# A change to a kernel

A Trainium2 kernel in Tile for eight cores. Each change is traced through the code before it is run; then its result is given, and at the end why.

## The inputs

From the reference program:

~~~python
D_MODEL = 1024
BATCH = 1
SEQ = 256
DEPTH = 2
CHUNK = 64
Q_BLOCK = 128
MLA_HEADS = 8
MLA_Q_LORA = 384
MLA_KV_LORA = 256
MLA_NOPE_DIM = 64
MLA_ROPE_DIM = 32
MLA_V_DIM = 64
ROPE_THETA = 10000.0
SWA_Q_HEADS = 8
SWA_KV_HEADS = 2
SWA_HEAD_DIM = 64
SWA_WINDOW = 128
SWA_WINDOW_CHUNKS = SWA_WINDOW // CHUNK
DENSE_FF = 2816
N_EXPERTS = 8
TOP_K = 2
EXPERT_FF = 3584
N_DENSE = (DEPTH + 1) // 2
N_MOE = DEPTH // 2
N_BRANCHES = 2
RMS_EPS = 1e-6
NEG_INF = -1e30
IN_SIZES = (
    MLA_Q_LORA,
    MLA_KV_LORA,
    MLA_ROPE_DIM,
    SWA_Q_HEADS * SWA_HEAD_DIM,
    SWA_KV_HEADS * SWA_HEAD_DIM,
    SWA_KV_HEADS * SWA_HEAD_DIM,
    N_BRANCHES * D_MODEL,
)
IN_COLS = sum(IN_SIZES)
IN_OFFSETS = [int(v) for v in np.cumsum(IN_SIZES)[:-1]]
kernel_name = "hybrid_mla_swa_sink_moe_streaming"
_drawn_inputs = setup_float32
def setup_float32(seed: int = 0) -> dict:
    key = jax.random.key(0)
    ks = jax.random.split(key, 32)
    f32 = jnp.float32
    def nrm(k, shape, fan_in):
        return jax.random.normal(k, shape, f32) * (fan_in ** -0.5)
    def gain(k, shape):
        return 1.0 + 0.1 * jax.random.normal(k, shape, f32)
    return {
        "x": jax.random.normal(ks[0], (BATCH, SEQ, D_MODEL), f32),
        "g_attn_norm": gain(ks[1], (DEPTH, D_MODEL)),
        "w_in": nrm(ks[2], (DEPTH, D_MODEL, IN_COLS), D_MODEL),
        "b_gate": 0.1 * jax.random.normal(ks[3], (DEPTH, N_BRANCHES * D_MODEL), f32),
        "g_q_norm": gain(ks[4], (DEPTH, MLA_Q_LORA)),
        "w_q_up": nrm(ks[5], (DEPTH, MLA_Q_LORA, MLA_HEADS * (MLA_NOPE_DIM + MLA_ROPE_DIM)), MLA_Q_LORA),
        "g_kv_norm": gain(ks[6], (DEPTH, MLA_KV_LORA)),
        "w_kv_up": nrm(ks[7], (DEPTH, MLA_KV_LORA, MLA_HEADS * (MLA_NOPE_DIM + MLA_V_DIM)), MLA_KV_LORA),
        "sinks": jax.random.normal(ks[8], (DEPTH, SWA_Q_HEADS), f32),
        "w_br_mla": nrm(ks[9], (DEPTH, MLA_HEADS * MLA_V_DIM, D_MODEL), MLA_HEADS * MLA_V_DIM),
        "w_br_swa": nrm(ks[10], (DEPTH, SWA_Q_HEADS * SWA_HEAD_DIM, D_MODEL), SWA_Q_HEADS * SWA_HEAD_DIM),
        "w_out": nrm(ks[11], (DEPTH, D_MODEL, D_MODEL), D_MODEL),
        "g_ffn_norm": gain(ks[12], (DEPTH, D_MODEL)),
        "dense_w_gate": nrm(ks[13], (N_DENSE, D_MODEL, DENSE_FF), D_MODEL),
        "dense_w_up": nrm(ks[14], (N_DENSE, D_MODEL, DENSE_FF), D_MODEL),
        "dense_w_down": nrm(ks[15], (N_DENSE, DENSE_FF, D_MODEL), DENSE_FF),
        "w_router": nrm(ks[16], (N_MOE, D_MODEL, N_EXPERTS), D_MODEL),
        "moe_w_gate": nrm(ks[17], (N_MOE, N_EXPERTS, D_MODEL, EXPERT_FF), D_MODEL),
        "moe_w_up": nrm(ks[18], (N_MOE, N_EXPERTS, D_MODEL, EXPERT_FF), D_MODEL),
        "moe_w_down": nrm(ks[19], (N_MOE, N_EXPERTS, EXPERT_FF, D_MODEL), EXPERT_FF),
        "g_final": gain(ks[20], (D_MODEL,)),
    }
def setup_float32(seed=0):
    import zlib
    import numpy as np
    out = dict(_drawn_inputs(seed))
    spreads = {}
    factors = {'g_q_norm': 3.485, 'sinks': 2.873}
    for name, (base, spread) in spreads.items():
        noise = np.random.default_rng([zlib.crc32(name.encode()), seed]).standard_normal(out[name].shape)
        drawn = base * np.exp(spread * noise) if base else spread * noise
        out[name] = __import__('jax').numpy.asarray(drawn.astype(out[name].dtype))
    for name, factor in factors.items():
        out[name] = (out[name] * factor).astype(out[name].dtype)
    return out
def setup_inputs():
    return {k: jnp.asarray(v).astype(jnp.bfloat16) for k, v in setup_float32(0).items()}
~~~

## The kernel

This version passes the check below.

~~~python
import numpy as np
import ml_dtypes
from contextlib import ExitStack
import concourse.bass as bass
from concourse import mybir
F32 = mybir.dt.float32
BF = mybir.dt.bfloat16
U32 = mybir.dt.uint32
I32 = mybir.dt.int32
ALU = mybir.AluOpType
ACTF = mybir.ActivationFunctionType
AX = mybir.AxisListType
GR = [list(range(8))]
MESH = ("core_a", "core_b", "hbm")
EPS = 1e-6
C = 96
D = 1024
LN_EXP, SILU = 6, 18
RELEASE = (7, 3, 4, 6, 11, 6, 3, 8, 3, 4, 4, 99)
def input_shard_spec():
    return {
        "w_q_up": (None, None, MESH),
        "w_kv_up": (None, None, MESH),
        "g_q_norm": (None, MESH),
        "g_kv_norm": (None, MESH),
        "w_br_mla": (None, None, MESH),
        "w_br_swa": (None, None, MESH),
        "w_out": (None, None, MESH),
        "g_ffn_norm": (None, MESH),
        "sinks": (None, MESH),
        "w_router": (None, MESH, None),
        "dense_w_gate": (None, None, MESH),
        "dense_w_up": (None, None, MESH),
        "dense_w_down": (None, MESH, None),
        "moe_w_gate": (None, MESH, None, None),
        "moe_w_up": (None, MESH, None, None),
        "moe_w_down": (None, MESH, None, None),
    }
def _consts():
    p = np.arange(128)
    cb = np.zeros((128, 864), np.float32)
    cb[:, 0:128] = np.eye(128)
    cb[:, 128:256] = (p[:, None] <= p[None, :])
    for j in range(32):
        cb[96 + (j + 16) % 32, 256 + j] = 1.0
    for i in range(2):
        for t in range(16):
            cb[t::16, 288 + 32 * i + 16 * i + t] = 1.0
    ch = p // 64
    diag = np.where(ch[None, :] <= ch[:, None], 0.0, -1e30)
    cb[:, 352:480] = diag
    cb[:, 608:736] = diag
    cb[:, 736:864] = p[None, :] + 1
    cf = np.zeros((64, 512), np.float32)
    inv = 1.0 / (10000.0 ** (np.arange(0, 32, 2, dtype=np.float32) / 32))
    ang = np.arange(256, dtype=np.float32)[:, None] * inv[None, :]
    cos = np.concatenate([np.cos(ang).T, np.cos(ang).T], 0)
    sin = np.concatenate([-np.sin(ang).T, np.sin(ang).T], 0)
    cf[0:32, 0:256] = cos
    cf[32:64, 0:256] = sin
    cf[32:64, 256:512] = 2 * cos
    cf[0:32, 256:512] = 2 * sin
    pc = np.zeros((8, 128, 385), np.float32)
    for h in range(8):
        slope = np.float32(2.0 ** (-8.0 * (h + 1.0) / 8))
        for b, (qb, kb) in enumerate(((0, 0), (1, 0), (1, 1))):
            q = qb * 128 + p[:, None]
            k = kb * 128 + p[None, :]
            ok = (k // 64 <= q // 64) & (k // 64 >= q // 64 - 1)
            pc[h, :, b * 128:(b + 1) * 128] = np.where(ok, -slope * np.abs(q - k), -1e30)
        pc[h, :, 384] = h
    return cb.astype(ml_dtypes.bfloat16), cf, pc
def kernel(tc, ins, outs):
    nc = tc.nc
    out = outs[0]
    V, S, T, G = nc.vector, nc.scalar, nc.tensor, nc.gpsimd
    cb_np, cf_np, pc_np = _consts()
    cb_d = nc.inline_tensor(cb_np, name="constb")
    cf_d = nc.inline_tensor(cf_np, name="constf")
    pc_d = nc.inline_tensor(pc_np, name="constp")
    def table(n):
        S.add_instruction(mybir.InstLoadActFuncSet(act_func_set_id=n, name=nc.get_next_instruction_name(), ins=[], outs=[]))
    es = ExitStack()
    cpool = es.enter_context(tc.sbuf_pool(name="cpool", bufs=1))
    wpool = es.enter_context(tc.sbuf_pool(name="wpool", bufs=1))
    mpool = es.enter_context(tc.sbuf_pool(name="mpool", bufs=5))
    apool = es.enter_context(tc.sbuf_pool(name="apool", bufs=1))
    psum = es.enter_context(tc.psum_pool(name="psum", bufs=7))
    wpsum = es.enter_context(tc.psum_pool(name="wpsum", bufs=1))
    es.enter_context(tc.manual_schedule(engines={mybir.EngineType.PE, mybir.EngineType.Activation, mybir.EngineType.DVE, mybir.EngineType.SP}))
    def bank(name, dt=F32):
        return psum.tile([128, 512 if dt == F32 else 1024], dt, name=name, tag="bank")
    NB = {32: 24, 64: 6, 256: 7, 512: 10, 1024: 11, 2048: 3, 4096: 7}
    def act(shape, dt, name):
        n = int(np.prod(shape[1:])) * (2 if dt == BF else 4)
        c = next(x for x in sorted(NB) if n <= x)
        return apool.tile(shape, dt, name=name, tag=f"t{c}", bufs=NB[c])
    xtok = act([128, 2, D], BF, "xtok")
    nc.sync.dma_start(out=xtok[:, 0, :], in_=ins["x"][0, 0:128])
    nc.scalar.dma_start(out=xtok[:, 1, :], in_=ins["x"][0, 128:256])
    pid = nc.sync.partition_id()
    gpid = nc.gpsimd.partition_id()
    cb = cpool.tile([128, 864], BF, name="cb")
    nc.scalar.dma_start(out=cb[:], in_=cb_d[:, :])
    ident, upper, perm, sel = cb[:, 0:128], cb[:, 128:256], cb[:, 256:288], cb[:, 288:352]
    mlamask, iot = cb[:, 352:736], cb[:, 736:864]
    grow = cpool.tile([16, 128], BF, name="grow")
    nc.scalar.dma_start(out=grow[:], in_=ins["g_attn_norm"][:, :].rearrange("l (k p) -> (l k) p", p=128))
    glat = cpool.tile([128, 2], BF, name="glat")
    G.dma_start(out=glat[0:48, :], in_=ins["g_q_norm"][:, :].rearrange("l p -> p l"))
    G.dma_start(out=glat[64:96, :], in_=ins["g_kv_norm"][:, :].rearrange("l p -> p l"))
    pc = cpool.tile([128, 385], F32, name="pc")
    ecol = pc[:, 384:385]
    cf = cpool.tile([128, 512], F32, name="cf")
    qrope, krope = cf[:, 0:256], cf[:, 256:512]
    bg = cpool.tile([128, 2, 2], BF, name="bg")
    gff = cpool.tile([128, 2], BF, name="gff")
    snk = cpool.tile([128, 2], BF, name="snk")
    gfin = cpool.tile([32, D], BF, name="gfin")
    wr = cpool.tile([128, 8], BF, name="wr")
    G.dma_start(out=snk[:], in_=ins["sinks"][:, :].rearrange("l o -> (l o)").partition_broadcast(128))
    G.dma_start(out=gff[:], in_=ins["g_ffn_norm"][:, :].rearrange("l p -> p l"))
    table(LN_EXP)
    epsc = cpool.tile([128, 5], F32, name="epsc")
    for i_, N_ in enumerate((D, 384, 256)):
        V.memset(epsc[:, i_:i_ + 1], N_ * EPS)
    V.memset(epsc[:, 3:4], float(np.log(16.0)))
    V.memset(epsc[:, 4:5], float(np.log(32.0)))
    ones = cpool.tile([128, 128], BF, name="ones")
    V.memset(ones[:], 1.0)
    wsrc = cpool.tile([128, 256], BF, name="wsrc")
    V.memset(wsrc[:], 0.5)
    wps = wpsum.tile([128, 512], F32, name="wps")
    def warm(n):
        for _ in range(n):
            T.matmul(wps[:, 0:256], lhsT=wsrc[:, 0:128], rhs=wsrc[:], start=True, stop=True, skip_group_check=True)
    glf = cpool.tile([128, 2], F32, name="glf")
    V.memset(glf[:], 1.0)
    tokn = cpool.tile([1, 32], F32, name="tokn")
    W = []
    pending = []
    def wload(dst, src):
        pending.append((dst, src))
    def pump(n, after=None):
        for _ in range(min(n, len(pending))):
            dst, src = pending.pop(0)
            one = nc.sync.dma_start(out=dst, in_=src)
            if after is not None:
                tc.add_manual_dep(one.ins, after.ins.name, mybir.DependencyInfo(mybir.DependencyClass.Sync, mybir.DependencyReason.DATA), reason="behind the exchange")
    def load_attn(l):
        w = {}
        wi = ins["w_in"]
        w["L"] = wpool.tile([128, 8, 128], BF, name=f"wL{l}", tag="wL")
        w["QK"] = wpool.tile([128, 8, 128], BF, name=f"wQK{l}", tag="wQK")
        w["V"] = wpool.tile([128, 8, 64], BF, name=f"wV{l}", tag="wV")
        w["GT"] = wpool.tile([128, 8, 2, 128], BF, name=f"wGT{l}", tag="wGT")
        w["Q"] = wpool.tile([48, 8, 128], BF, name=f"wQ{l}", tag="wQ")
        w["KV"] = wpool.tile([96, 8, 128], BF, name=f"wKV{l}", tag="wKV")
        w["BM"] = wpool.tile([64, 8, 128], BF, name=f"wBM{l}", tag="wBM")
        w["BS"] = wpool.tile([64, 8, 128], BF, name=f"wBS{l}", tag="wBS")
        w["O"] = wpool.tile([128, 8, 128], BF, name=f"wO{l}", tag="wO")
        def cols(dst, off, n):
            wload(dst, wi[l, :, bass.ds(off, n)].rearrange("(k p) n -> p k n", p=128))
        if l == 0:
            V.memset(w["L"][:, :, 48:64], 0.0)
        cols(w["L"][:, :, 0:48], pid * 48, 48)
        cols(w["L"][:, :, 64:96], pid * 32 + 384, 32)
        cols(w["L"][:, :, 96:128], 640, 32)
        kvh = (pid // 4) * 64
        cols(w["QK"][:, :, 0:64], pid * 64 + 672, 64)
        cols(w["QK"][:, :, 64:128], kvh + 1184, 64)
        cols(w["V"][:], kvh + 1312, 64)
        if l == 0:
            wload(pc[:], pc_d[bass.ds(pid, 1)].rearrange("o p n -> (o p) n"))
            wload(cf[64:128], cf_d[:, :])
        wload(w["Q"][:, :, 0:96], ins["w_q_up"][l].rearrange("(r p) n -> p r n", p=48))
        wload(w["KV"][64:96], ins["w_kv_up"][l].rearrange("(r p) n -> p r n", p=32))
        cols(w["GT"][:, :, 1, :], pid * 128 + 2464, 128)
        cols(w["GT"][:, :, 0, :], pid * 128 + 1440, 128)
        wload(w["BS"][:], ins["w_br_swa"][l].rearrange("(r p) n -> p r n", p=64))
        wload(w["BM"][:], ins["w_br_mla"][l].rearrange("(r p) n -> p r n", p=64))
        wload(w["O"][:], ins["w_out"][l].rearrange("(k p) n -> p k n", p=128))
        W.append(w)
    load_attn(0)
    wdg = mpool.tile([128, 8, 352], BF, name="wdg", tag="mg")
    wdu = mpool.tile([128, 8, 352], BF, name="wdu", tag="mu")
    wdd = mpool.tile([128, 3, D], BF, name="wdd", tag="md")
    for h in range(2):
        wload(wdg[:, 4 * h:4 * h + 4, :], ins["dense_w_gate"][0, 512 * h:512 * h + 512].rearrange("(k p) n -> p k n", p=128))
        wload(wdu[:, 4 * h:4 * h + 4, :], ins["dense_w_up"][0, 512 * h:512 * h + 512].rearrange("(k p) n -> p k n", p=128))
    wload(wdd[:, 0:2, :], ins["dense_w_down"][0, 0:256].rearrange("(k p) n -> p k n", p=128))
    wload(wdd[0:96, 2, :], ins["dense_w_down"][0, 256:352])
    load_attn(1)
    MG, MU, MD = [], [], []
    for j in range(7):
        g = mpool.tile([128, 8, 512], BF, name="mg", tag="mg")
        u = mpool.tile([128, 8, 512], BF, name="mu", tag="mu")
        d = mpool.tile([128, 4, D], BF, name="md", tag="md")
        for h in range(4):
            wload(g[:, 2 * h:2 * h + 2, :], ins["moe_w_gate"][0, 0, 256 * h:256 * h + 256, 512 * j:512 * j + 512].rearrange("(k p) n -> p k n", p=128))
            wload(u[:, 2 * h:2 * h + 2, :], ins["moe_w_up"][0, 0, 256 * h:256 * h + 256, 512 * j:512 * j + 512].rearrange("(k p) n -> p k n", p=128))
        for h in range(4):
            wload(d[:, h, :], ins["moe_w_down"][0, 0, 512 * j + 128 * h:512 * j + 128 * h + 128, :])
        MG.append(g)
        MU.append(u)
        MD.append(d)
    pump(10)
    xs = act([128, 2, 128], BF, "xs")
    G.dma_start(out=bg[:, 0, :], in_=ins["b_gate"][0].rearrange("(b n) -> n b", b=2)[bass.ds(gpid * 128, 128), :])
    G.dma_start(out=bg[:, 1, :], in_=ins["b_gate"][1].rearrange("(b n) -> n b", b=2)[bass.ds(gpid * 128, 128), :])
    nstream = [0]
    nrel = [0]
    def bcast(dst, src, pattern, kind="repeat", mark=None):
        nstream[0] += 1
        n = nstream[0]
        with tc.collective(replica_groups=GR, shared_outs=[dst], sems=1, stream=f"s{n}") as cc:
            (r,) = cc.sems
            inc = cc.remote_dma_broadcast_einops(dst, src, remote_sem=r, **{kind: pattern})
            if mark is not None:
                one = G.tensor_copy(tokn[:, n:n + 1], mark)
                pump(RELEASE[nrel[0]], one)
                nrel[0] += 1
            cc.wait_inc(r, inc, acquire=[dst])
    warm(20)
    ssx = act([128, 2], F32, "ssx")
    rx = act([128, 2], F32, "rx")
    xn = act([128, 2, D], BF, "xn")
    gat = cpool.tile([128, 16], F32, name="gat")
    pgr = bank("pgr", BF)
    pt = [bank("pt", BF) for _ in range(2)]
    jnk = act([128, D], BF, "jnk")
    jnk2 = act([128, D], BF, "jnk")
    S.activation(jnk[:], xtok[:, 0, :], ACTF.Square, accum_out=ssx[:, 0:1])
    V.tensor_tensor_reduce(jnk2[:], xtok[:, 1, :], xtok[:, 1, :], 1.0, 0.0, ALU.mult, ALU.add, ssx[:, 1:2])
    for i in range(2):
        lnx = act([128, 1], F32, "lnx")
        S.activation(lnx[:], ssx[:, i:i + 1], ACTF.Ln, bias=epsc[:, 0:1])
        S.activation(rx[:, i:i + 1], lnx[:], ACTF.Exp, scale=-0.5)
        V.tensor_scalar(xn[:, i, :], xtok[:, i, :], rx[:, i:i + 1], 32.0, op0=ALU.mult, op1=ALU.mult)
    T.transpose(pgr[:, 0:16], grow[:], ident[0:16, 0:16])
    V.tensor_copy(gat[:], pgr[:, 0:16])
    V.tensor_copy(glf[0:48, :], glat[0:48, :])
    V.tensor_copy(glf[64:96, :], glat[64:96, :])
    warm(5)
    XT = act([128, 8, 256], BF, "XT")
    for i in range(2):
        for k in range(8):
            T.transpose(pt[k // 4][:, 256 * (k % 4) + 128 * i:256 * (k % 4) + 128 * i + 128], xn[:, i, 128 * k:128 * k + 128], ident)
    for k in range(8):
        src = pt[k // 4][:, 256 * (k % 4):256 * (k % 4) + 256]
        if k < 4:
            S.activation(XT[:, k, :], src, ACTF.Copy, scale=gat[:, k:k + 1])
        else:
            V.tensor_scalar(XT[:, k, :], src, gat[:, k:k + 1], None, op0=ALU.mult)
    def rsq(ps, i, shape, name, lift=None):
        ln = act(shape, F32, name + "ln")
        S.activation(ln[:], ps, ACTF.Ln, bias=epsc[0:shape[0], i:i + 1])
        t = act(shape, F32, name)
        if lift is None:
            S.activation(t[:], ln[:], ACTF.Exp, scale=-0.5)
        else:
            S.activation(t[:], ln[:], ACTF.Exp, scale=-0.5, bias=lift)
        return t
    class Soft:
        def scores(self, ps, rows, bias, scale):
            sc = self.sc = act([128, 384], F32, "sc")
            if rows is None:
                V.scalar_tensor_tensor(sc[:], ps, scale, bias, op0=ALU.mult, op1=ALU.add)
            else:
                V.scalar_tensor_tensor(sc[:, 0:128], ps[:, 0:128], rows[:, 0:1], bias[:, 0:128], op0=ALU.mult, op1=ALU.add)
                V.scalar_tensor_tensor(sc[:, 128:384], ps[:, 128:384], rows[:, 1:2], bias[:, 128:384], op0=ALU.mult, op1=ALU.add)
        def top(self, sink):
            self.sink = sink
            m = act([128, 2], F32, "mx")
            nm = self.nm = act([128, 2], F32, "nm")
            V.tensor_reduce(m[:, 0:1], self.sc[:, 0:128], axis=AX.X, op=ALU.max)
            V.tensor_reduce(m[:, 1:2], self.sc[:, 128:384], axis=AX.X, op=ALU.max)
            if sink is not None:
                V.tensor_scalar(nm[:], m[:], sink, -1.0, op0=ALU.max, op1=ALU.mult)
            else:
                V.tensor_scalar(nm[:], m[:], -1.0, None, op0=ALU.mult)
        def exps(self):
            p = self.p = act([128, 384], BF, "p")
            den = self.den = act([128, 2], F32, "den")
            nm, sc = self.nm, self.sc
            S.activation(p[:, 0:128], sc[:, 0:128], ACTF.Exp, bias=nm[:, 0:1], accum_out=den[:, 0:1])
            S.activation(p[:, 128:384], sc[:, 128:384], ACTF.Exp, bias=nm[:, 1:2], accum_out=den[:, 1:2])
            if self.sink is not None:
                self.es = act([128, 2], F32, "es")
                S.activation(self.es[:], nm[:], ACTF.Exp, bias=self.sink)
        def norm(self):
            if self.sink is not None:
                V.tensor_tensor(self.den[:], self.den[:], self.es[:], ALU.add)
            rec = act([128, 2], F32, "rec")
            V.reciprocal(rec[:], self.den[:])
            pn = self.pn = act([128, 384], BF, "pn")
            V.tensor_scalar(pn[:, 0:128], self.p[:, 0:128], rec[:, 0:1], None, op0=ALU.mult)
            V.tensor_scalar(pn[:, 128:384], self.p[:, 128:384], rec[:, 1:2], None, op0=ALU.mult)
        def turn(self):
            pt = bank("ppt", BF)
            for b in range(3):
                T.transpose(pt[:, 128 * b:128 * b + 128], self.pn[:, 128 * b:128 * b + 128], ident)
            self.pT = act([128, 384], BF, "pT")
            V.tensor_copy(self.pT[:], pt[:, 0:384])
        def values(self, vt):
            po = bank("po")
            T.matmul(po[0:64, 0:256], lhsT=vt[:, 0, :], rhs=self.pT[:, 0:256], start=True, stop=False, skip_group_check=True)
            T.matmul(po[0:64, 128:256], lhsT=vt[:, 1, :], rhs=self.pT[:, 256:384], start=False, stop=True, skip_group_check=True)
            o = act([64, 256], BF, "o")
            S.copy(o[:], po[0:64, 0:256])
            O = act([64, 8, 256], BF, "O")
            bcast(O[:], o[:], "R p f -> S p R f", mark=o[0:1, 0:1])
            return O
    def attn(l, rhs, res):
        w = W[l]
        def proj(wt, name, m=128):
            ps = bank(name)
            for k in range(8):
                T.matmul(ps[0:m, 0:256], lhsT=wt(k), rhs=rhs(k), start=(k == 0), stop=(k == 7))
            return ps
        psL = proj(lambda k: w["L"][:, k, :], "psL")
        L = act([128, 256], BF, "L")
        V.tensor_scalar(L[:], psL[:, 0:256], glf[:, l:l + 1], None, op0=ALU.mult)
        LAT = act([96, 8, 256], BF, "LAT")
        bcast(LAT[:], L[0:96, :], "R p f -> S p R f")
        lsq = act([96, 256], BF, "lsq")
        S.activation(lsq[:], psL[0:96, 0:256], ACTF.Square)
        psQK = proj(lambda k: w["QK"][:, k, :], "psQK")
        ps1 = bank("ps1")
        T.matmul(ps1[0:1, 0:256], lhsT=ones[0:48, 0:1], rhs=lsq[0:48, :], start=True, stop=True)
        T.matmul(ps1[0:1, 256:512], lhsT=ones[64:96, 0:1], rhs=lsq[64:96, :], start=True, stop=True)
        qT = act([64, 256], BF, "qT")
        kT = act([64, 256], BF, "kT")
        S.copy(qT[:], psQK[0:64, 0:256])
        S.copy(kT[:], psQK[64:128, 0:256])
        s2 = act([1, 512], BF, "s2")
        S.copy(s2[:], ps1[0:1, :])
        SS = cpool.tile([8, 512], BF, name=f"SS{l}")
        bcast(SS[:], s2[:], "R p f -> S (R p) f", mark=s2[:, 0:1])
        psP = bank("psP")
        T.matmul(psP[64:96, 0:256], lhsT=perm[96:128, :], rhs=L[96:128, :], start=True, stop=True)
        psV = proj(lambda k: w["V"][:, k, :], "psV", 64)
        psS = bank("psS")
        T.matmul(psS[:, 0:128], lhsT=qT[:, 0:128], rhs=kT[:, 0:128], start=True, stop=True)
        T.matmul(psS[:, 128:384], lhsT=qT[:, 128:256], rhs=kT[:, 0:256], start=True, stop=True)
        vT = act([64, 256], BF, "vT")
        S.copy(vT[:], psV[0:64, 0:256])
        if l == 0:
            dup_rope(0)
        KT = act([96, 256], BF, "KT")
        kr1 = act([96, 256], F32, "kr1")
        kr2 = act([96, 256], F32, "kr2")
        if l == 0:
            V.tensor_copy(snkf[:], snk[:])
            V.tensor_copy(gfff[:], gff[:])
        V.tensor_tensor(kr2[64:96, :], psP[64:96, 0:256], krope[64:96, :], ALU.mult)
        V.tensor_tensor(kr1[64:96, :], L[96:128, :], krope[96:128, :], ALU.mult)
        V.tensor_tensor(KT[64:96, :], kr1[64:96, :], kr2[64:96, :], ALU.add)
        sw = Soft()
        sw.scores(psS[:, 0:384], None, pc[:, 0:384], 0.125)
        sw.top(snkf[:, l:l + 1])
        psQ = bank("psQ")
        for r in range(8):
            T.matmul(psQ[:, 0:256], lhsT=w["Q"][:, r, :], rhs=LAT[0:48, r, :], start=(r == 0), stop=(r == 7))
        pvt = bank("pvt", BF)
        for i in range(2):
            T.transpose(pvt[:, 64 * i:64 * i + 64], vT[:, 128 * i:128 * i + 128], ident[0:64, 0:64])
        vt = act([128, 2, 64], BF, "vt")
        S.copy(vt[:], pvt[:, 0:128].rearrange("p (i d) -> p i d", i=2))
        psK = bank("psK")
        for r in range(8):
            T.matmul(psK[0:64, 0:256], lhsT=w["KV"][64:96, r, 0:64], rhs=LAT[64:96, r, :], start=(r == 0), stop=(r == 7))
        QT = act([96, 256], BF, "QT")
        S.copy(QT[0:64, :], psQ[0:64, 0:256])
        psR = bank("psR")
        T.matmul(psR[0:64, 0:256], lhsT=ones[0:8, 0:64], rhs=SS[:, 256:512], start=True, stop=True)
        for i in range(2):
            for j in range(2):
                T.matmul(psR[:, 256 + 2 * j + i:257 + 2 * j + i], lhsT=SS[:, 256 * j + 128 * i:256 * j + 128 * i + 128], rhs=ones[0:8, 0:1], start=True, stop=True)
        psVm = bank("psVm")
        for i in range(2):
            for r in range(8):
                T.matmul(psVm[:, 64 * i:64 * i + 64], lhsT=LAT[64:96, r, 128 * i:128 * i + 128], rhs=w["KV"][64:96, r, 64:128], start=(r == 0), stop=(r == 7))
        sw.exps()
        rkv = rsq(psR[0:64, 0:256], 2, [64, 256], "rkv")
        rqc = rsq(psR[:, 256:258], 1, [128, 2], "rqc")
        rkc = rsq(psR[:, 258:260], 2, [128, 2], "rkc", lift=epsc[:, 3:4])
        qr1 = act([96, 256], F32, "qr1")
        qr2 = act([96, 256], F32, "qr2")
        V.tensor_tensor(qr1[64:96, :], psQ[64:96, 0:256], qrope[64:96, :], ALU.mult)
        V.tensor_tensor(qr2[64:96, :], psQ[96:128, 0:256], qrope[96:128, :], ALU.mult)
        V.tensor_tensor(QT[64:96, :], qr1[64:96, :], qr2[64:96, :], ALU.add)
        sw.norm()
        V.scalar_tensor_tensor(KT[0:64, :], psK[0:64, 0:256], 32.0, rkv[:], op0=ALU.mult, op1=ALU.mult)
        warm(2)
        sw.turn()
        psS2 = bank("psS2")
        T.matmul(psS2[:, 0:128], lhsT=QT[:, 0:128], rhs=KT[:, 0:128], start=True, stop=True)
        T.matmul(psS2[:, 128:384], lhsT=QT[:, 128:256], rhs=KT[:, 0:256], start=True, stop=True)
        psG1 = proj(lambda k: w["GT"][:, k, 1, :], "psG")
        vm = act([128, 2, 64], BF, "vm")
        for i in range(2):
            S.activation(vm[:, i, :], psVm[:, 64 * i:64 * i + 64], ACTF.Copy, scale=rkc[:, i:i + 1])
        ml = Soft()
        ml.scores(psS2[:, 0:384], rqc, mlamask, None)
        OS = sw.values(vt)
        ml.top(None)
        ml.exps()
        if l == 0:
            V.tensor_copy(bgf[:], bg[:])
        z1 = act([128, 256], F32, "gz")
        V.tensor_scalar(z1[:], psG1[:, 0:256], bgf[:, l, 1:2], -40.0, op0=ALU.add, op1=ALU.max)
        psG0 = proj(lambda k: w["GT"][:, k, 0, :], "psG")
        z0 = act([128, 256], F32, "gz")
        warm(2)
        def sigmoid(z, name):
            e = act([128, 256], F32, "ge")
            S.activation(e[:], z[:], ACTF.Exp, scale=-1.0)
            S.activation(e[:], e[:], ACTF.Ln, bias=1.0)
            g = act([128, 256], F32, name)
            S.activation(g[:], e[:], ACTF.Exp, scale=-1.0)
            return g
        g1 = sigmoid(z1, "g1")
        ml.norm()
        ml.turn()
        V.tensor_scalar(z0[:], psG0[:, 0:256], bgf[:, l, 0:1], -40.0, op0=ALU.add, op1=ALU.max)
        OM = ml.values(vm)
        g0 = sigmoid(z0, "g0")
        xres = res()
        psB = bank("psB")
        for r in range(8):
            T.matmul(psB[:, 0:256], lhsT=w["BS"][:, r, :], rhs=OS[:, r, :], start=(r == 0), stop=(r == 7))
        ms = act([128, 256], F32, "ms")
        V.tensor_tensor(ms[:], g1[:], psB[:, 0:256], ALU.mult)
        warm(7)
        psB2 = bank("psB2")
        for r in range(8):
            T.matmul(psB2[:, 0:256], lhsT=w["BM"][:, r, :], rhs=OM[:, r, :], start=(r == 0), stop=(r == 7))
        mm = act([128, 256], F32, "mm")
        V.tensor_tensor(mm[:], g0[:], psB2[:, 0:256], ALU.mult)
        mg = act([128, 256], BF, "mgd")
        V.tensor_tensor(mg[:], mm[:], ms[:], ALU.add)
        MGt = act([128, 8, 256], BF, "MGt")
        bcast(MGt[:], mg[:], "R p f -> S p R f", mark=mg[0:1, 0:1])
        warm(18)
        psY = bank("psY")
        for r in range(8):
            T.matmul(psY[:, 0:256], lhsT=w["O"][:, r, :], rhs=MGt[:, r, :], start=(r == 0), stop=(r == 7))
        xnew = act([128, 256], F32, "xnew")
        V.tensor_tensor(xnew[:], psY[:, 0:256], xres, ALU.add)
        return xnew
    def dup_rope(l):
        w = W[l]
        S.copy(w["Q"][:, :, 96:112], w["Q"][:, :, 80:96])
        S.copy(w["Q"][:, :, 112:128], w["Q"][:, :, 64:80])
    bgf = cpool.tile([128, 2, 2], F32, name="bgf")
    snkf = cpool.tile([128, 2], F32, name="snkf")
    gfff = cpool.tile([128, 2], F32, name="gfff")
    G.dma_start(out=xs[:], in_=ins["x"][0, :, bass.ds(gpid * 128, 128)].rearrange("(i p) d -> p i d", p=128))
    def first_res():
        pxs = bank("pxs", BF)
        for i in range(2):
            T.transpose(pxs[:, 128 * i:128 * i + 128], xs[:, i, :], ident)
        xres = act([128, 256], F32, "xres")
        S.copy(xres[:], pxs[:, 0:256])
        return xres[:]
    x1 = attn(0, lambda k: XT[:, k, :], first_res)
    xg = act([128, 256], BF, "xg")
    V.tensor_scalar(xg[:], x1[:], gfff[:, 0:1], None, op0=ALU.mult)
    XT1 = act([128, 8, 256], BF, "XT1")
    bcast(XT1[:], xg[:], "R p f -> S p R f")
    sq = act([128, 256], BF, "sq")
    S.activation(sq[:], x1[:], ACTF.Square)
    ps = bank("ps1")
    T.matmul(ps[0:1, 0:256], lhsT=ones[:, 0:1], rhs=sq[:], start=True, stop=True)
    s1 = act([1, 256], BF, "s1")
    S.copy(s1[:], ps[0:1, 0:256])
    SSx = cpool.tile([8, 256], BF, name="SSx")
    bcast(SSx[:], s1[:], "R p f -> S (R p) f", mark=s1[:, 0:1])
    x1T = cpool.tile([128, 8, 32], F32, name="x1T")
    x1d = act([128, 8, 32], F32, "x1d")
    S.copy(x1d[:], x1[:].rearrange("p (s t) -> p s t", s=8))
    bcast(x1T[:], x1d[:], "R p S f -> S p R f", kind="rearrange")
    warm(12)
    pb = bank("pb")
    T.matmul(pb[:, 0:256], lhsT=ones[0:8, :], rhs=SSx[:], start=True, stop=True)
    rb1 = rsq(pb[:, 0:256], 0, [128, 256], "rb1")
    G.dma_start(out=wr[:], in_=ins["w_router"][0])
    G.dma_start(out=gfin[:], in_=ins["g_final"][:].partition_broadcast(32))
    hs = act([128, 3, 256], BF, "hs")
    MS = (128, 128, 96)
    zs, us, es_ = {}, {}, {}
    def dense_in(f, q):
        m = MS[f]
        pg = bank("pg")
        wt = (wdg, wdu)[q]
        for k in range(8):
            T.matmul(pg[0:m, 0:256], lhsT=wt[:, k, 128 * f:128 * f + m], rhs=XT1[:, k, :], start=(k == 0), stop=(k == 7))
        z = act([128, 256], F32, "zz")
        V.scalar_tensor_tensor(z[0:m], pg[0:m, 0:256], 32.0, rb1[0:m], op0=ALU.mult, op1=ALU.mult)
        if q == 0:
            e = act([128, 256], F32, "ze")
            S.activation(e[0:m], z[0:m], ACTF.Exp, scale=-1.0)
            zs[f], es_[f] = z, e
        else:
            V.tensor_tensor(z[0:m], z[0:m], zs[f][0:m], ALU.mult)
            us[f] = z
    def dense_gate(f):
        m, e = MS[f], es_[f]
        V.tensor_scalar(e[0:m], e[0:m], 1e18, None, op0=ALU.min)
        S.activation(e[0:m], e[0:m], ACTF.Ln, bias=1.0)
        S.activation(e[0:m], e[0:m], ACTF.Exp, scale=-1.0)
    def dense_out(f):
        m = MS[f]
        V.tensor_tensor(hs[0:m, f, :], us[f][0:m], es_[f][0:m], ALU.mult)
    def dense_down(f):
        m = MS[f]
        for j in range(8):
            T.matmul(pds[j // 2][:, 256 * (j % 2):256 * (j % 2) + 256], lhsT=wdd[0:m, f, 128 * j:128 * j + 128], rhs=hs[0:m, f, :], start=(f == 0 and j % 2 == 0), stop=(f == 2), skip_group_check=True)
    dense_in(0, 0)
    dense_gate(0)
    dense_in(0, 1)
    dense_in(1, 0)
    dense_out(0)
    dense_gate(1)
    dense_in(1, 1)
    dense_in(2, 0)
    dense_out(1)
    dense_gate(2)
    dense_in(2, 1)
    pds = [bank("pd") for _ in range(4)]
    dense_down(0)
    dense_out(2)
    dense_down(1)
    dense_down(2)
    dup_rope(1)
    Y = act([128, 8, 8, 32], BF, "Y")
    for jj in range(4):
        for q in range(2):
            dst = Y[:, :, 2 * jj + q, :]
            src = pds[jj][:, 256 * q:256 * q + 256].rearrange("p (s t) -> p s t", s=8)
            if q == 0:
                S.copy(dst, src)
            else:
                V.tensor_copy(dst, src)
    YR = act([128, 8, 256], BF, "YR")
    bcast(YR[:], Y[:].rearrange("p s k t -> p s (k t)"), "R p S f -> S p R f", kind="rearrange", mark=Y[0:1, 0, 7, 0:1])
    warm(18)
    psX = bank("psX")
    for r in range(8):
        T.matmul(psX[:, 0:256], lhsT=ident, rhs=YR[:, r, :], start=(r == 0), stop=(r == 7))
    x2T = act([128, 8, 32], F32, "x2T")
    V.tensor_tensor(x2T[:], psX[:, 0:256].rearrange("p (k t) -> p k t", k=8), x1T[:], ALU.add)
    sq2 = act([128, 8, 32], BF, "sq2")
    S.activation(sq2[:], x2T[:], ACTF.Square)
    psq = bank("psq")
    for k in range(8):
        T.matmul(psq[:, 0:32], lhsT=ones[:], rhs=sq2[:, k, :], start=(k == 0), stop=(k == 7))
    xg2 = act([128, 8, 32], F32, "xg2")
    V.tensor_tensor(xg2[:], x2T[:], gat[:, 8:16].unsqueeze(2).to_broadcast([128, 8, 32]), ALU.mult)
    r2 = rsq(psq[:, 0:32], 0, [128, 32], "r2")
    h2 = act([128, 8, 32], BF, "h2")
    V.scalar_tensor_tensor(h2[:], xg2[:], 32.0, r2[:].unsqueeze(1).to_broadcast([128, 8, 32]), op0=ALU.mult, op1=ALU.mult)
    HT = act([128, 8, 8, 32], BF, "HT")
    bcast(HT[:].rearrange("p r k t -> p r (k t)"), h2[:].rearrange("p k t -> p (k t)"), "R p f -> S p R f", mark=h2[0:1, 0, 0:1])
    x2c = cpool.tile([128, 8, 32], F32, name="x2c")
    x2d = act([128, 8, 32], F32, "x2d")
    S.copy(x2d[:], h2[:])
    S.copy(x2d[:], x2T[:])
    bcast(x2c[:], x2d[:], "R p S f -> S p R f", kind="rearrange")
    warm(19)
    wrg = cpool.tile([128, 8], F32, name="wrg")
    V.tensor_scalar(wrg[:], wr[:], gfff[:, 1:2], None, op0=ALU.mult)
    V.memset(W[1]["L"][:, :, 48:64], 0.0)
    x3 = attn(1, lambda k: HT[:, :, k, :], lambda: x2c[:].rearrange("p r t -> p (r t)"))
    xg3 = act([128, 256], BF, "xg3")
    V.tensor_scalar(xg3[:], x3[:], gfff[:, 1:2], None, op0=ALU.mult)
    sq3 = act([128, 256], BF, "sq3")
    S.activation(sq3[:], x3[:], ACTF.Square)
    pl = bank("pl")
    for i in range(2):
        T.matmul(pl[:, 9 * i:9 * i + 8], lhsT=x3[:, 128 * i:128 * i + 128], rhs=wrg[:], start=True, stop=True)
    for i in range(2):
        T.matmul(pl[:, 9 * i + 8:9 * i + 9], lhsT=sq3[:, 128 * i:128 * i + 128], rhs=ones[:, 0:1], start=True, stop=True)
    lp = act([128, 18], F32, "lp")
    V.tensor_copy(lp[:], pl[:, 0:18])
    LG = cpool.tile([128, 8, 18], F32, name="LG")
    bcast(LG[:], lp[:], "R p f -> S p R f")
    ph = bank("ph", BF)
    for i in range(2):
        T.transpose(ph[:, 128 * i:128 * i + 128], xg3[:, 128 * i:128 * i + 128], ident)
    hm = act([128, 256], BF, "hm")
    S.copy(hm[:], ph[:, 0:256])
    H = act([128, 8, 2, 128], BF, "H")
    bcast(H[:].rearrange("p r i d -> p r (i d)"), hm[:], "R p f -> S p R f", mark=hm[0:1, 0:1])
    x3b = act([128, 256], BF, "x3b")
    S.copy(x3b[:], x3[:])
    warm(17)
    lg = act([128, 18], F32, "lg")
    V.tensor_reduce(lg[:], LG[:].rearrange("p r f -> p f r"), axis=AX.X, op=ALU.add)
    top = act([128, 2, 8], F32, "top")
    idx = act([128, 2, 8], U32, "idx")
    for i in range(2):
        V.max(top[:, i, :], lg[:, 9 * i:9 * i + 8])
    for i in range(2):
        V.max_index(idx[:, i, :], top[:, i, :], lg[:, 9 * i:9 * i + 8])
    selm = act([128, 2, 2], F32, "selm")
    V.tensor_scalar(selm[:], idx[:, :, 0:2], ecol, None, op0=ALU.is_equal)
    mask = act([128, 2], BF, "mask")
    V.tensor_tensor(mask[:], selm[:, :, 0], selm[:, :, 1], ALU.add)
    dd = act([128, 2], F32, "dd")
    V.tensor_tensor(dd[:], top[:, :, 1], top[:, :, 0], ALU.subtract)
    pps = bank("pps")
    T.matmul(pps[:, 0:2], lhsT=upper, rhs=mask[:], start=True, stop=False, skip_group_check=True)
    T.matmul(pps[:, 1:2], lhsT=ones[:], rhs=mask[:, 0:1], start=False, stop=True, skip_group_check=True)
    T.matmul(pps[:, 2:4], lhsT=ones[:], rhs=mask[:], start=True, stop=True)
    warm(6)
    pos = act([128, 2], F32, "pos")
    V.tensor_tensor(pos[:], pps[:, 0:2], mask[:], ALU.mult)
    Pm = act([128, 2, C], BF, "Pm")
    for i in range(2):
        V.tensor_scalar(Pm[:, i, :], iot[:, 0:C], pos[:, i:i + 1], None, op0=ALU.is_equal)
    r3 = act([128, 2], F32, "r3")
    S.activation(r3[:], lg[:].rearrange("p (i f) -> p i f", i=2)[:, :, 8], ACTF.Ln, bias=epsc[:, 0:1])
    S.activation(r3[:], r3[:], ACTF.Exp, scale=-0.5)
    r32 = act([128, 2], F32, "r32")
    G.tensor_scalar(r32[:], r3[:], 32.0, None, op0=ALU.mult)
    rhi = act([128, 2, 128], BF, "rhi")
    rlo = act([128, 2, 128], BF, "rlo")
    for i in range(2):
        S.activation(rhi[:, i, :], ones[:], ACTF.Copy, scale=r32[:, i:i + 1])
    table(SILU)
    for i in range(2):
        G.tensor_scalar(rlo[:, i, :], rhi[:, i, :], -1.0, r32[:, i:i + 1], op0=ALU.mult, op1=ALU.add)
    prs = bank("prs")
    for i in range(2):
        T.matmul(prs[:, 0:C], lhsT=rhi[:, i, :], rhs=Pm[:, i, :], start=(i == 0), stop=False)
        T.matmul(prs[:, 0:C], lhsT=rlo[:, i, :], rhs=Pm[:, i, :], start=False, stop=(i == 1))
    rsl = act([128, C], F32, "rsl")
    V.tensor_tensor(dd[:], dd[:], r32[:], ALU.mult)
    th2 = act([128, 2], F32, "th2")
    S.activation(th2[:], dd[:], ACTF.Tanh, scale=0.5)
    V.tensor_copy(rsl[:], prs[:, 0:C])
    HGs = [act([128, 4, C], BF, "HG") for _ in range(2)]
    for hf in range(2):
        pg = bank("pgat")
        for kk in range(4):
            k = 4 * hf + kk
            for i in range(2):
                T.matmul(pg[:, C * kk:C * kk + C], lhsT=H[:, k, i, :], rhs=Pm[:, i, :], start=(i == 0), stop=(i == 1))
        warm(2)
        V.tensor_tensor(HGs[hf][:], pg[:, 0:4 * C].rearrange("p (k c) -> p k c", k=4), rsl[:].unsqueeze(1).to_broadcast([128, 4, C]), ALU.mult)
    PWT = act([C, 256], BF, "PWT")
    wt = act([128, 2], F32, "wt")
    PW = act([128, 2, C], BF, "PW")
    def combine_weights():
        pp = act([128, 2, 2], F32, "pp")
        V.tensor_scalar(pp[:, :, 0], th2[:], -0.5, 0.5, op0=ALU.mult, op1=ALU.add)
        V.tensor_scalar(pp[:, :, 1], th2[:], 0.5, 0.5, op0=ALU.mult, op1=ALU.add)
        wsel = act([128, 2, 2], F32, "wsel")
        V.tensor_tensor(wsel[:], selm[:], pp[:], ALU.mult)
        V.tensor_tensor(wt[:], wsel[:, :, 0], wsel[:, :, 1], ALU.add)
        for i in range(2):
            V.tensor_scalar(PW[:, i, :], Pm[:, i, :], wt[:, i:i + 1], None, op0=ALU.mult)
    def combine_turn():
        pwp = bank("pwp", BF)
        for i in range(2):
            T.transpose(pwp[0:C, 128 * i:128 * i + 128], PW[:, i, :], ident)
        V.tensor_copy(PWT[:], pwp[0:C, 0:256])
    X = act([128, 2, D], BF, "X")
    G.memset(X[:], 0.0)
    def own_columns():
        px = bank("px", BF)
        for i in range(2):
            T.transpose(px[:, 128 * i:128 * i + 128], x3b[:, 128 * i:128 * i + 128], ident)
        xt3 = act([128, 2, 128], BF, "xt3")
        V.tensor_copy(xt3[:], px[:, 0:256].rearrange("p (i d) -> p i d", i=2))
        G.dma_start(out=X[:, :, bass.ds(gpid * 128, 128)], in_=xt3[:])
    cnt = act([1, 1], I32, "cnt")
    csum = act([1, 2], F32, "csum")
    V.tensor_copy(csum[:], pps[0:1, 2:4])
    V.tensor_tensor(cnt[:], csum[:, 0:1], csum[:, 1:2], ALU.add)
    def overflow():
        load = nc.values_load(cnt[0:1, 0:1], min_val=0, max_val=256)
        with tc.If(load > C):
            posn = act([128, 2], F32, "posn")
            Pn = act([128, 2, C], BF, "Pn")
            Wn = act([128, 2, C], BF, "Wn")
            rsn = act([128, C], F32, "rsn")
            HN = [act([128, 4, C], BF, "HN") for _ in range(2)]
            WTn = act([C, 256], BF, "WTn")
            gn = act([128, 8, 128], BF, "gn")
            un = act([128, 8, 128], BF, "un")
            dn = act([128, D], BF, "dn")
            tn = act([128, C], F32, "tn")
            an = act([128, C], BF, "an")
            ysn = act([C, 512], BF, "ysn")
            yn = [bank("yn") for _ in range(2)]
            pwn = bank("pwn", BF)
            pa, pb_ = bank("pa"), bank("pb_")
            zz = act([128, C], BF, "zz")
            V.memset(zz[:], 0.0)
            for n in range(1, (256 + C - 1) // C):
                V.tensor_scalar(posn[:], pos[:], float(-C * n), None, op0=ALU.add)
                for i in range(2):
                    V.tensor_scalar(Pn[:, i, :], iot[:, 0:C], posn[:, i:i + 1], None, op0=ALU.is_equal)
                    V.tensor_scalar(Wn[:, i, :], Pn[:, i, :], wt[:, i:i + 1], None, op0=ALU.mult)
                for i in range(2):
                    T.matmul(pa[:, 0:C], lhsT=rhi[:, i, :], rhs=Pn[:, i, :], start=(i == 0), stop=False)
                    T.matmul(pa[:, 0:C], lhsT=rlo[:, i, :], rhs=Pn[:, i, :], start=False, stop=(i == 1))
                V.tensor_copy(rsn[:], pa[:, 0:C])
                for hf in range(2):
                    for kk in range(4):
                        for i in range(2):
                            T.matmul(pb_[:, C * kk:C * kk + C], lhsT=H[:, 4 * hf + kk, i, :], rhs=Pn[:, i, :], start=(i == 0), stop=(i == 1))
                    V.tensor_tensor(HN[hf][:], pb_[:, 0:4 * C].rearrange("p (k c) -> p k c", k=4), rsn[:].unsqueeze(1).to_broadcast([128, 4, C]), ALU.mult)
                for i in range(2):
                    T.transpose(pwn[0:C, 128 * i:128 * i + 128], Wn[:, i, :], ident)
                V.tensor_copy(WTn[:], pwn[0:C, 0:256])
                for h in range(2):
                    T.matmul(yn[h][0:C, :], lhsT=zz[:], rhs=H[:, 0:2].rearrange("p k i d -> p (k i d)"), start=True, stop=False)
                with tc.For_i(0, 28 * 128, 128) as fo:
                    nc.sync.dma_start(out=gn[:], in_=ins["moe_w_gate"][0, 0, :, bass.ds(fo, 128)].rearrange("(k p) n -> p k n", p=128))
                    nc.sync.dma_start(out=un[:], in_=ins["moe_w_up"][0, 0, :, bass.ds(fo, 128)].rearrange("(k p) n -> p k n", p=128))
                    nc.sync.dma_start(out=dn[:], in_=ins["moe_w_down"][0, 0, bass.ds(fo, 128), :])
                    for q, wt_ in enumerate((gn, un)):
                        for k in range(8):
                            T.matmul(pa[:, C * q:C * q + C], lhsT=wt_[:, k, :], rhs=HN[k // 4][:, k % 4, :], start=(k == 0), stop=(k == 7))
                    S.activation(tn[:], pa[:, 0:C], ACTF.Silu)
                    V.tensor_tensor(an[:], pa[:, C:2 * C], tn[:], ALU.mult)
                    for h in range(2):
                        T.matmul(yn[h][0:C, :], lhsT=an[:], rhs=dn[:, 512 * h:512 * h + 512], start=False, stop=False)
                for h in range(2):
                    T.matmul(yn[h][0:C, :], lhsT=zz[:], rhs=H[:, 0:2].rearrange("p k i d -> p (k i d)"), start=False, stop=True)
                for h in range(2):
                    V.tensor_copy(ysn[:], yn[h][0:C, :])
                    for i in range(2):
                        T.matmul(pb_[:], lhsT=WTn[:, 128 * i:128 * i + 128], rhs=ysn[:], start=True, stop=True)
                        V.tensor_tensor(X[:, i, 512 * h:512 * h + 512], X[:, i, 512 * h:512 * h + 512], pb_[:], ALU.add)
    y0, y1 = bank("y0"), bank("y1")
    prev = None
    def down(f, a):
        T.matmul(y0[0:C, :], lhsT=a[:], rhs=MD[f // 4][:, f % 4, 0:512], start=(f == 0), stop=(f == 27))
        T.matmul(y1[0:C, :], lhsT=a[:], rhs=MD[f // 4][:, f % 4, 512:1024], start=(f == 0), stop=(f == 27))
    def gate_up(fs):
        ps = [bank("pgu") for _ in fs]
        for hf in range(2):
            for f, p in zip(fs, ps):
                o = 128 * (f % 4)
                for q, wt_ in enumerate((MG[f // 4], MU[f // 4])):
                    for kk in range(4):
                        k = 4 * hf + kk
                        T.matmul(p[:, C * q:C * q + C], lhsT=wt_[:, k, o:o + 128], rhs=HGs[hf][:, kk, :], start=(q == 0 and k == 0), stop=(q == 1 and k == 7), skip_group_check=True)
        return ps
    early = gate_up((0, 1))
    for f in range(28):
        pgu = early[f] if f < 2 else gate_up((f,))[0]
        th = act([128, C], F32, "eth")
        S.activation(th[:], pgu[:, 0:C], ACTF.Silu)
        a = act([128, C], BF, "ea")
        V.tensor_tensor(a[:], pgu[:, C:2 * C], th[:], ALU.mult)
        if prev is not None:
            down(*prev)
        prev = (f, a)
        if f == 0:
            combine_weights()
        if f == 2:
            own_columns()
        if f == 3:
            combine_turn()
        if f == 20:
            overflow()
    table(LN_EXP)
    pps_ = [bank("ppart") for _ in range(4)]
    def own(q):
        T.matmul(pps_[q][:], lhsT=ident, rhs=X[:, q % 2, 512 * (q // 2):512 * (q // 2) + 512], start=True, stop=False)
    own(0)
    own(1)
    down(*prev)
    own(2)
    own(3)
    ys = [act([C, 512], BF, "ys") for _ in range(2)]
    V.tensor_copy(ys[0][:], y0[0:C, :])
    S.copy(ys[1][:], y1[0:C, :])
    PR2 = act([128, 2, 2, 512], BF, "PR2")
    PRs = []
    for h in range(2):
        PB = act([128, 2, 512], BF, "PB")
        for i in range(2):
            pp_ = pps_[2 * h + i]
            T.matmul(pp_[:], lhsT=PWT[:, 128 * i:128 * i + 128], rhs=ys[h][:], start=False, stop=True)
            if i == 0:
                S.copy(PB[:, i, :], pp_[:])
            else:
                V.tensor_copy(PB[:, i, :], pp_[:])
        PR = PR2[:, h]
        bcast(PR, PB[:], "R (S t) i d -> S (R t) i d", kind="rearrange")
        PRs.append(PR)
    warm(14)
    fg = act([32, D], F32, "fg")
    fin = act([32, D], BF, "fin")
    fsq = act([32, 512], F32, "fsq")
    acc = act([32, 6], F32, "acc")
    PARTS = [(bank("fs"), h, lo, lo + 256) for h in range(2) for lo in (0, 256)]
    for fb, h, lo, hi in PARTS:
        for i in range(2):
            T.matmul(fb[0:32, 0:hi - lo], lhsT=sel[:, 32 * i:32 * i + 32], rhs=PRs[h][:, i, lo:hi], start=(i == 0), stop=(i == 1))
    def square(q):
        fb, h, lo, hi = PARTS[q]
        S.activation(fsq[:, 0:hi - lo], fb[0:32, 0:hi - lo], ACTF.Square, accum_out=acc[:, q:q + 1])
    def gain(q):
        fb, h, lo, hi = PARTS[q]
        V.scalar_tensor_tensor(fg[:, 512 * h + lo:512 * h + hi], fb[0:32, 0:hi - lo], 32.0, gfin[:, 512 * h + lo:512 * h + hi], op0=ALU.mult, op1=ALU.mult)
    for h in range(2):
        square(2 * h)
        gain(2 * h + 1)
        square(2 * h + 1)
        gain(2 * h)
        if h == 0:
            V.tensor_scalar(acc[:, 4:5], acc[:, 0:1], acc[:, 1:2], D * EPS, op0=ALU.add, op1=ALU.add)
    V.tensor_tensor(acc[:, 5:6], acc[:, 4:5], acc[:, 2:3], ALU.add)
    rs = act([32, 1], F32, "rs")
    S.activation(rs[:], acc[:, 3:4], ACTF.Ln, bias=acc[:, 5:6])
    S.activation(rs[:], rs[:], ACTF.Exp, scale=-0.5)
    V.tensor_scalar(fin[:, 0:512], fg[:, 0:512], rs[:], None, op0=ALU.mult)
    S.activation(fin[:, 640:1024], fg[:, 640:1024], ACTF.Copy, scale=rs[:])
    V.tensor_scalar(fin[:, 512:640], fg[:, 512:640], rs[:], None, op0=ALU.mult)
    for h in range(2):
        FR = mpool.tile([32, 8, 512], BF, name="FR", tag=("mg", "mu")[h])
        bcast(FR[:], fin[:, 512 * h:512 * h + 512], "R p f -> S p R f")
        for i in range(2):
            nc.sync.dma_start(out=out[0, 128 * i:128 * i + 128, 512 * h:512 * h + 512].rearrange("(r t) d -> t r d", t=16), in_=FR[16 * i:16 * i + 16])
    assert not pending
    es.close()
~~~

## The check

Each version is built for the chip and then run in the instruction-level simulator with its race detector on. The run must end, and the outputs must be finite and agree with the reference within bounds. A version can fail by a data race, a semaphore race, a deadlock, NaN or inf, wrong values, a read of memory that it has not written, or a refusal by the build. The simulator fills memory that was never written with NaN and refuses most reads of bytes that still belong to an earlier tile. Tile gives a tile its slot at its first write; tiles of one tag take their slots in the order in which the code first writes them, while other ready work may be reordered; a deadlock over slots is found when the kernel is built. The race detector takes semaphore waits and drains, with what follows from them, as order. Queue order serves between TensorE's matmuls and transposes, except in the row-tile case below; on another engine it does not order a compute instruction's write after an earlier compute instruction's read, whatever the distance. It also counts as data races, when nothing orders them, two engines on one PSUM bank and 32-partition quadrant, reads included; two matmuls from different row tiles of one tiling mode into one bank and quadrant; and two Pool instructions in which different Q7 cores both read or both write the same 16 partitions, the cores being counted from each operand's start partition. A wait on an engine's compute instruction covers its earlier compute instructions. Most reads of SBUF or PSUM bytes last written under another tensor's name are refused, padding included.

## Change 1, to the kernel above

~~~diff
--- before.py
+++ after.py
@@ -680,6 +680,8 @@
     csum = act([1, 2], F32, "csum")
     V.tensor_copy(csum[:], pps[0:1, 2:4])
     V.tensor_tensor(cnt[:], csum[:, 0:1], csum[:, 1:2], ALU.add)
+    ncol = act([1, 1], I32, "ncol")
+    V.tensor_scalar(ncol[:], cnt[:], 1, C, op0=ALU.max, op1=ALU.min)
     def overflow():
         load = nc.values_load(cnt[0:1, 0:1], min_val=0, max_val=256)
         with tc.If(load > C):
@@ -696,8 +698,7 @@
             an = act([128, C], BF, "an")
             ysn = act([C, 512], BF, "ysn")
             yn = [bank("yn") for _ in range(2)]
-            pwn = bank("pwn", BF)
-            pa, pb_ = bank("pa"), bank("pb_")
+            pa = bank("pa")
             zz = act([128, C], BF, "zz")
             V.memset(zz[:], 0.0)
             for n in range(1, (256 + C - 1) // C):
@@ -712,8 +713,9 @@
                 for hf in range(2):
                     for kk in range(4):
                         for i in range(2):
-                            T.matmul(pb_[:, C * kk:C * kk + C], lhsT=H[:, 4 * hf + kk, i, :], rhs=Pn[:, i, :], start=(i == 0), stop=(i == 1))
-                    V.tensor_tensor(HN[hf][:], pb_[:, 0:4 * C].rearrange("p (k c) -> p k c", k=4), rsn[:].unsqueeze(1).to_broadcast([128, 4, C]), ALU.mult)
+                            T.matmul(pa[:, C * kk:C * kk + C], lhsT=H[:, 4 * hf + kk, i, :], rhs=Pn[:, i, :], start=(i == 0), stop=(i == 1))
+                    V.tensor_tensor(HN[hf][:], pa[:, 0:4 * C].rearrange("p (k c) -> p k c", k=4), rsn[:].unsqueeze(1).to_broadcast([128, 4, C]), ALU.mult)
+                pwn = pa[:].bitcast(BF)
                 for i in range(2):
                     T.transpose(pwn[0:C, 128 * i:128 * i + 128], Wn[:, i, :], ident)
                 V.tensor_copy(WTn[:], pwn[0:C, 0:256])
@@ -735,25 +737,33 @@
                 for h in range(2):
                     V.tensor_copy(ysn[:], yn[h][0:C, :])
                     for i in range(2):
-                        T.matmul(pb_[:], lhsT=WTn[:, 128 * i:128 * i + 128], rhs=ysn[:], start=True, stop=True)
-                        V.tensor_tensor(X[:, i, 512 * h:512 * h + 512], X[:, i, 512 * h:512 * h + 512], pb_[:], ALU.add)
+                        T.matmul(pa[:], lhsT=WTn[:, 128 * i:128 * i + 128], rhs=ysn[:], start=True, stop=True)
+                        V.tensor_tensor(X[:, i, 512 * h:512 * h + 512], X[:, i, 512 * h:512 * h + 512], pa[:], ALU.add)
     y0, y1 = bank("y0"), bank("y1")
     prev = None
     def down(f, a):
         T.matmul(y0[0:C, :], lhsT=a[:], rhs=MD[f // 4][:, f % 4, 0:512], start=(f == 0), stop=(f == 27))
         T.matmul(y1[0:C, :], lhsT=a[:], rhs=MD[f // 4][:, f % 4, 512:1024], start=(f == 0), stop=(f == 27))
     def gate_up(fs):
-        ps = [bank("pgu") for _ in fs]
+        ps = [pgus[f % 2] for f in fs]
         for hf in range(2):
             for f, p in zip(fs, ps):
                 o = 128 * (f % 4)
                 for q, wt_ in enumerate((MG[f // 4], MU[f // 4])):
                     for kk in range(4):
                         k = 4 * hf + kk
-                        T.matmul(p[:, C * q:C * q + C], lhsT=wt_[:, k, o:o + 128], rhs=HGs[hf][:, kk, :], start=(q == 0 and k == 0), stop=(q == 1 and k == 7), skip_group_check=True)
+                        to, mov = p[:, C * q:C * q + C], HGs[hf][:, kk, :]
+                        if f >= 2:
+                            to, mov = to.shape_from_register(shp), mov.shape_from_register(shp)
+                        T.matmul(to, lhsT=wt_[:, k, o:o + 128], rhs=mov, start=(q == 0 and k == 0), stop=(q == 1 and k == 7), skip_group_check=True)
         return ps
+    pgus = [bank("pgu") for _ in range(2)]
+    shp = T.shape_register(0)
     early = gate_up((0, 1))
     for f in range(28):
+        if f == 2:
+            n_used = nc.values_load(ncol[0:1, 0:1], engines=(mybir.EngineType.PE,), min_val=1, max_val=C)
+            T.move_shape([shp], [[(1, n_used)]])
         pgu = early[f] if f < 2 else gate_up((f,))[0]
         th = act([128, C], F32, "eth")
         S.activation(th[:], pgu[:, 0:C], ACTF.Silu)
~~~

### Trace

1. The hunks in order.
- New tile `ncol`, [1,1] int32, tag t32, written on VectorE from `cnt`.
- `overflow` drops banks `pwn` and `pb_` and keeps `yn` (2) and `pa` (1).
- Token gather in `overflow`: output moves from `pb_` to `pa`; `pwn` becomes `pa[:].bitcast(BF)`.
- Final products in `overflow`: output moves from `pb_` to `pa`.
- `gate_up`: the per-step `bank("pgu")` becomes `pgus[f % 2]`; for f >= 2 output and moving operand take their shape from `shp`.
- `pgus` (2 banks) and `shp` are made before `early`.
- At f == 2, a register load of `ncol` on TensorE's queue and `T.move_shape`.

2. `ncol`: `V.tensor_scalar(ncol[:], cnt[:], 1, C, op0=ALU.max, op1=ALU.min)`. `cnt` is written one line before on VectorE, and Tile tracks that read-after-write with its own semaphore. The Trainium skill's Vector engine page says integers are converted to fp32 and stay exact below 2^24; 0 to 256 is far below. The values are 1 for count 0, 64 for count 64 and 96 for count 200. The tile is 4 bytes, so tag t32 with 24 slots. Small tiles alive around it are `selm`, `mask`, `dd`, `pos`, `r3`, `r32`, `th2`, `wt`, `cnt`, `csum`, then `pp` and `wsel`: about a dozen. No slot shortage.

3. Is `ncol` the right bound on used columns? `pps[:, 2:4]` holds the two token blocks' mask sums, so `cnt` is their total. `pos` runs 1..cnt over selected tokens, with the second block shifted by the first block's total, and 0 for others. `iot` is `p + 1`, so `Pm` has a one only in columns 0..cnt-1. With cnt = 64, columns 64..95 of `Pm` are all zero. The bound matches.

4. Bank count on tag "bank", 7 slots. Early: `pgus` 2. At f = 1, `down(0)` first writes `y0`, `y1`: 4. At f = 2, `px` makes 5 and is released after `xt3` is copied. At f = 3, `pwp` likewise. At f = 20, `yn` 2 and `pa` 1 make 2 + 2 + 2 + 1 = 7. That fits exactly, and 5 + 2 + 2 = 9 is why two banks were removed. Must the slots rotate strictly? The earlier form kept `y0` and `y1` across 26 later `pgu` tiles on 7 slots, which works only with a free pool. After the loop, four `ppart` beside `y0`, `y1` make 6; `pgus` have had their last reads in the a of f = 26 and f = 27, both placed before `own(0)`. No cycle of slots.

5. Two banks instead of rotation: gate_up(2) overwrites `pgus[0]`, last read by Silu (0:96) on ScalarE and the multiply (96:192) on VectorE in trip 0. Both stand earlier in their engines' orders than trip 2, and neither depends on gate_up(2). Tile makes TensorE wait on them. ScalarE and VectorE both read one bank, but the multiply takes `th`, so it starts after Silu. For f = 14 the pair is `pgus[0]` against trip 12; for f = 27, `pgus[1]` against trip 25. TensorE writes one bank while readers use the other. No bank collision and no wait cycle.

6. Partial writes: with n_used = 64 at f = 2, gate covers columns 0..63 and up covers 96..159. Silu reads 0..95 and the multiply reads 96..191. Who wrote 64..95 and 160..191? Trips 0 and 1 go with `f >= 2` false, so `pgus[0]` and `pgus[1]` get full 192 columns, under the same tile names. The first matmul of trip 2 has `start=True`. Per the Trainium skill's PSUM page, this clears the written bits over the whole bank but not the data, and unwritten bytes stay readable. Do those bytes hold NaN? They come from `HGs` columns 64..95, which are gather sums over zero columns of `Pm` times `rsl` = 0, hence 0. Silu(0) times 0 is 0, so `a` columns there are 0. Even otherwise the matching `PWT` rows are zero.

7. Accumulation: q = 0, k = 0 starts the bank; the remaining gate matmuls add. The order is hf 0: q0 k0..3, q1 k0..3; hf 1: q0 k4..7, q1 k4..7. Up's first matmul at columns 96.. finds bits clear and overwrites; later ones add on exactly the same n_used columns, as the shape is constant. The column sets of gate and up stay disjoint, n_used being at most 96.

8. Register shape: `[[(1, n_used)]]` gives one free dimension of step 1. `p[:, C*q:C*q+C]` is fp32 step 1, and `HGs[hf][:, kk, :]` is bf16 step 1, so one shape serves both, with equal counts. Partitions remain 128. The largest shape, 96, is inside the static slice, so no bounds are passed. Dependencies recorded from the static slice would be a superset of the bytes touched. How the builder accepts a register shape on a matmul operand is not printed here.

9. Order of the register: `values_load` on PE must follow the VectorE write of `ncol`; it is an ordinary tile read, so Tile adds the wait. `move_shape` follows it in the same instruction stream, and gate_up(2) comes after. The register is never rewritten, and nothing in `overflow` touches `shp`, so trips 21..27 still use n_used. The If block's own matmuls have fixed shapes.

10. `overflow` on one bank `pa`: scale sums into 0:96, copied to `rsn`; then the gather into 0:384, read into `HN[0]`, and again for `HN[1]`; then bf16 transposes through the bitcast view into [0:96, 0:256], copied to `WTn`; then gate and up; then `pa[:]` of 512 columns, read by the add into `X`. Each write follows a read of the same tile, so Tile's tracking orders it. Is the bitcast view another tensor? It is the same tile's address pattern, 1024 bf16 in 2 KiB. Transpose pairs are aligned with unit step and length 128, so each element lands where addressed. In the gather each column group starts and finishes before the next, so the bit clearing harms nothing. The q = 1 start in the inner loop comes after q = 0 is complete.

11. The riskiest access is the read of columns n_used..95 of `pgus` after a narrower group. The full-width `early` writes into those same two tiles close it, with zeros. Banks total 7 of 7 at f = 20. What remains open is only the builder's treatment of shape registers on matmul operands. A clean run is the forecast.

Verdict before the run: it passes the check (chance of passing: 77 in 100).

### Result

The version passed the check.

## Why change 1 passed

A near version deadlocked:

~~~text
concourse.bass_interp.DeadlockException: Deadlock detected!
Tile pa_1961 (needed by I-1944, BassTileConditionalBlock from kernel.py::687) is waiting for a slot of tag 'bank' of pool 'psum' (bufs=7); only 5 of that tag's slots are held (by pgu_1436, pgu_1437, pgu_1438, y0_1434, y1_1435), but this control-flow block can't start until as many are free as its body uses.
If the tiles on a line above must be live at the same time, raise bufs= for their tag or give some of them another tag.
Core 0, ins I-2125, InstMatmult from kernel.py::758 deadlocked waiting for instruction I-1944, BassTileConditionalBlock from kernel.py::687 to start in instruction I-2125
[cut]
~~~

From that version to this one:

~~~diff
--- before.py
+++ after.py
@@ -699,6 +699,5 @@
             ysn = act([C, 512], BF, "ysn")
             yn = [bank("yn") for _ in range(2)]
-            pwn = bank("pwn", BF)
-            pa, pb_ = bank("pa"), bank("pb_")
+            pa = bank("pa")
             zz = act([128, C], BF, "zz")
             V.memset(zz[:], 0.0)
@@ -715,6 +714,7 @@
                     for kk in range(4):
                         for i in range(2):
-                            T.matmul(pb_[:, C * kk:C * kk + C], lhsT=H[:, 4 * hf + kk, i, :], rhs=Pn[:, i, :], start=(i == 0), stop=(i == 1))
-                    V.tensor_tensor(HN[hf][:], pb_[:, 0:4 * C].rearrange("p (k c) -> p k c", k=4), rsn[:].unsqueeze(1).to_broadcast([128, 4, C]), ALU.mult)
+                            T.matmul(pa[:, C * kk:C * kk + C], lhsT=H[:, 4 * hf + kk, i, :], rhs=Pn[:, i, :], start=(i == 0), stop=(i == 1))
+                    V.tensor_tensor(HN[hf][:], pa[:, 0:4 * C].rearrange("p (k c) -> p k c", k=4), rsn[:].unsqueeze(1).to_broadcast([128, 4, C]), ALU.mult)
+                pwn = pa[:].bitcast(BF)
                 for i in range(2):
                     T.transpose(pwn[0:C, 128 * i:128 * i + 128], Wn[:, i, :], ident)
@@ -738,6 +738,6 @@
                     V.tensor_copy(ysn[:], yn[h][0:C, :])
                     for i in range(2):
-                        T.matmul(pb_[:], lhsT=WTn[:, 128 * i:128 * i + 128], rhs=ysn[:], start=True, stop=True)
-                        V.tensor_tensor(X[:, i, 512 * h:512 * h + 512], X[:, i, 512 * h:512 * h + 512], pb_[:], ALU.add)
+                        T.matmul(pa[:], lhsT=WTn[:, 128 * i:128 * i + 128], rhs=ysn[:], start=True, stop=True)
+                        V.tensor_tensor(X[:, i, 512 * h:512 * h + 512], X[:, i, 512 * h:512 * h + 512], pa[:], ALU.add)
     y0, y1 = bank("y0"), bank("y1")
     prev = None
@@ -746,5 +746,5 @@
         T.matmul(y1[0:C, :], lhsT=a[:], rhs=MD[f // 4][:, f % 4, 512:1024], start=(f == 0), stop=(f == 27))
     def gate_up(fs):
-        ps = [pgus[f % 3] for f in fs]
+        ps = [pgus[f % 2] for f in fs]
         for hf in range(2):
             for f, p in zip(fs, ps):
@@ -754,13 +754,13 @@
                         k = 4 * hf + kk
                         to, mov = p[:, C * q:C * q + C], HGs[hf][:, kk, :]
-                        if f >= 3:
+                        if f >= 2:
                             to, mov = to.shape_from_register(shp), mov.shape_from_register(shp)
                         T.matmul(to, lhsT=wt_[:, k, o:o + 128], rhs=mov, start=(q == 0 and k == 0), stop=(q == 1 and k == 7), skip_group_check=True)
         return ps
-    pgus = [bank("pgu") for _ in range(3)]
+    pgus = [bank("pgu") for _ in range(2)]
     shp = T.shape_register(0)
     early = gate_up((0, 1))
     for f in range(28):
-        if f == 3:
+        if f == 2:
             n_used = nc.values_load(ncol[0:1, 0:1], engines=(mybir.EngineType.PE,), min_val=1, max_val=C)
             T.move_shape([shp], [[(1, n_used)]])
~~~

The tightest place is tag "bank" with bufs=7. At the conditional block two `pgus`, `y0` and `y1` are live, and the body takes two `yn` and one `pa`: 4 + 3 = 7, exactly the pool.

In the near version `pgus = [bank("pgu") for _ in range(3)]` held three, so five slots were held, as its message says (`pgu_1436`, `pgu_1437`, `pgu_1438`, `y0_1434`, `y1_1435`). Its body asked for `yn` twice, `pwn`, `pa` and `pb_`: five, with two free. The block could not start, and matmul I-2125 waited for it. Likely that matmul is a later trip's, which still needs the held banks; the message does not name the trip.

The rule, as the message puts it for tag "bank": this block, whose body's banks are all new, starts only when as many of that tag's slots are free as its body uses. Either edit alone fails by count: 3 + 2 + 3 = 8, or 2 + 2 + 5 = 9 (not run).

One `pa` serves every product except the `yn` sums, because each use of the bank is read out before the next use begins, and Tile orders these accesses.

Narrow groups leave old columns in `pgus`. `if f >= 2` keeps the first fill of both tiles full width, so those columns hold finite zeros. The PSUM page says a starting matmul clears bits, not data.

On a chip. No chip run of this version is shown, and a pass in the simulator leaves that open.

The trace in hindsight. The forecast was right. Step 4 decided it: 2 + 2 + 2 + 1 = 7, and its 5 + 2 + 2 = 9 is also right. Step 6 closed the stale columns correctly by the full-width first two trips, but its fallback does not cover NaN: "Even otherwise the matching `PWT` rows are zero" is true of the rows, yet it would not mask NaN, since zero times NaN is NaN in the sum. Step 8 rested on an unprinted line, the builder's treatment of register shapes on matmul operands; the pass settles that the build accepts them. Steps 5, 7, 9 and 10 recount correctly. Whether the simulated inputs took the overflow branch is not printed, so its values stay unshown by this result.

To carry over. When tiles of a tag become long-lived across a conditional block whose body's tiles of that tag are all new, add the slots held there to all slots its body uses and compare with bufs. When a loop writes fewer columns than its readers take, check that every reused tile was first filled at full width with finite values.
